# A change to a kernel

A Trainium2 kernel in Tile. Each change is traced through the code before it is run; then its result is given, and at the end why.

## The inputs

From the reference program:

~~~python
D_MODEL = 1024
BATCH = 1
SEQ = 256
DEPTH = 1
CHUNK = 64
GMLP_BLOCK = 128
GMLP_GROUPS = 4
GMLP_WIDTH = D_MODEL
GMLP_GROUP_DIM = GMLP_WIDTH // GMLP_GROUPS
SB_HEADS = 16
SB_HEAD_DIM = 64
SB_WIDTH = SB_HEADS * SB_HEAD_DIM
SB_QBLOCK = 128
D_FF = 2816
N_BRANCHES = 2
D_IN = 2 * GMLP_WIDTH + 3 * SB_WIDTH + N_BRANCHES * D_MODEL
EPS = 1e-6
DEPTH_2 = 2
N_HEADS = 16
HEAD_DIM = D_MODEL // N_HEADS
D_FF_2 = 4 * D_MODEL
N_A_LAYERS = DEPTH_2 // 2
N_B_LAYERS = DEPTH_2 - N_A_LAYERS
MOBA_BLOCK = 256
MOBA_TOPK = 3
MOBA_Q_CHUNK = 16
FOX_Q_BLOCK = 128
RMS_EPS = 1e-6
NEG_INF = -1e30
_drawn_inputs = setup_inputs
def setup_inputs(seed=0):
    out = dict(first_inputs(seed))
    for name, value in second_inputs(seed + 1).items():
        if name != "x":
            out[name + "_2"] = value
    return out
def setup_inputs(seed=0):
    import zlib
    import numpy as np
    out = dict(_drawn_inputs(seed))
    spreads = {}
    factors = {'b_gate': 5.164,
     'gmlp_ln_g': 4.17,
     'gmlp_ln_b': 3.738,
     'ff2_norm': 2.975,
     'attn_norm_2': 8.0,
     'kv_norm_2': 8.0,
     'mlp_norm_2': 3.553,
     'final_norm_2': 2.854}
    for name, (base, spread) in spreads.items():
        noise = np.random.default_rng([zlib.crc32(name.encode()), seed]).standard_normal(out[name].shape)
        drawn = base * np.exp(spread * noise) if base else spread * noise
        out[name] = __import__('jax').numpy.asarray(drawn.astype(out[name].dtype))
    for name, factor in factors.items():
        out[name] = (out[name] * factor).astype(out[name].dtype)
    return out
~~~

## The kernel

This version passes the check below. Parts that the changes do not touch are left out, as marked.

~~~python
from contextlib import ExitStack
import concourse.bass as bass
import concourse.tile as tile
from concourse import mybir
from concourse._compat import with_exitstack
F32 = mybir.dt.float32
F32R = mybir.dt.float32r
BF = mybir.dt.bfloat16
I32 = mybir.dt.int32
AF = mybir.ActivationFunctionType
OP = mybir.AluOpType
AX = mybir.AxisListType
D = 1024
T = 256
DFF = 2816
DFF2 = 4096
EPS = 1e-6
NEG = -1e30
RAW = 6
# ... lines 20 to 30 stand in the diff
def decoder_kernel(
    ctx: ExitStack,
    tc: tile.TileContext,
    x, ff1_norm, ff1_w_gate, ff1_w_up, ff1_w_down, mix_norm, w_in, b_gate, gmlp_ln_g, gmlp_ln_b,
    gmlp_w_s, gmlp_b_s, w_branch_a, w_branch_b, w_out, ff2_norm, ff2_w_gate, ff2_w_up,
    ff2_w_down, final_norm, attn_norm_2, moba_w_qkv_2, fox_w_q_2, w_o_2, kv_norm_2, w_kv_2,
    w_f_2, b_f_2, mlp_norm_2, w_up_2, w_down_2, final_norm_2,
    out,
):
    nc = tc.nc
    V, S, PE = nc.vector, nc.scalar, nc.tensor
    consts = ctx.enter_context(tc.tile_pool(name="consts", bufs=1))
    raws = ctx.enter_context(tc.tile_pool(name="raws", bufs=RAW))
    whis = ctx.enter_context(tc.tile_pool(name="whis", bufs=HI))
    wlos = ctx.enter_context(tc.tile_pool(name="wlos", bufs=LO))
# ... lines 46 to 59 stand in the diff
        return ap.rearrange("p (a b) -> p a b", a=2)
    def bc2(ap):
        return ap[:, None, :].to_broadcast([128, 2, T])
    halves, units, events, before, between = [], [], {}, {}, {}
    def at(u, fn, *a):
        events.setdefault(int(u), []).append((fn, a))
    def pre(u, fn, *a):
        before.setdefault(int(u), []).append((fn, a))
    def mid(u, fn, *a):
        between.setdefault(int(u), []).append((fn, a))
    def add(g):
        g.u0 = len(units)
        hs = []
        for k0 in range(0, g.ktiles, g.kph):
            hs.append(len(halves))
            halves.append((g, k0))
        n = len(hs) - g.stagger
        units.extend((g, [h]) for h in hs[:n])
        if g.stagger:
            units.append((g, hs[n:]))
        g.u1 = len(units) - 1
        return g
    raw_t, hi_t, lo_t = {}, {}, {}
# ... lines 83 to 89 left out
        t = raws.tile([128, g.kph, g.width], F32, name="raw", tag="raw")
        raw_t[h] = t
        off = 0
        for ap, c0, cols in g.srcs:
# ... lines 94 to 99 left out
    def split_hi(n):
        while state["hi"] <= min(n, len(halves) - 1):
            h = state["hi"]
            state["hi"] += 1
            hi_t[h] = whis.tile([128, 1024], F32R, name="whi", tag="whi")
            S.activation(hi_t[h], raw_t[h].rearrange("p k c -> p (k c)"), AF.Copy)
    def split_lo(n):
        while state["lo"] <= min(n, len(halves) - 1):
            h = state["lo"]
            state["lo"] += 1
            lo_t[h] = wlos.tile([128, 1024], F32R, name="wlo", tag="wlo")
            V.tensor_sub(lo_t[h], raw_t.pop(h).rearrange("p k c -> p (k c)"), raw32(hi_t[h]))
            issue_dma()
# ... lines 113 to 119 stand in the diff
            PE.matmul(dst, lhsT, rhs, start=not g.started[b], stop=stop, skip_group_check=True)
            g.started[b] = True
# ... lines 122 to 141 stand in the diff
                mm(b, g.ps[b], xh, hi_t[h][:, col:col + 512], False)
                mm(b, g.ps[b], xh, lo_t[h][:, col:col + 512], False)
            for ch in chs:
                col = kl * g.width + ch * 512
                b = tok * nch + ch
                mm(b, g.ps[b], xl, hi_t[h][:, col:col + 512], last)
        if g.tok:
# ... lines 149 to 174 left out
    ident = consts.tile([128, 128], F32)
    V.tensor_scalar(ident, jp, 0.0, None, op0=OP.is_equal)
# ... lines 177 to 179 left out
    def rows(ap, r, n, dst=gains):
# ... lines 181 to 188 left out
    G_FF1, G_MIX, G_FF2, G_FIN, G_AT, G_KV, G_MLP, G_BG = 0, 8, 16, 24, 32, 48, 56, 72
# ... lines 190 to 201 left out
        for dst, ap, pat in (
                (w_s, gmlp_w_s, [[128, 128], [128 * 128, 4], [1, 128]]),
                (bs_bc, gmlp_b_s, [[0, 128], [128, 4], [1, 128]]),
                (wf_raw, w_f_2, [[16, 128], [128 * 16, 8], [1, 16]]),
                (bf_col, b_f_2, [[1, 16], [1, 1]])):
            nc.sync.dma_start(dst, bass.AP(tensor=ap.tensor, offset=ap.offset, ap=pat))
    gcol = consts.tile([128, 128], F32)
    gfa = consts.tile([128, 8], F32)
    ones = consts.tile([128, 128], F32)
# ... lines 211 to 216 left out
    xT = consts.tile([128, 8, T], F32)
# ... lines 218 to 225 left out
    def late_consts():
# ... lines 227 to 234 left out
        V.tensor_scalar(dist[:, 0:128], dist[:, 256:384], 128.0, None, op0=OP.add)
        V.memset(maskA[:, 0:128], 0.0)
        V.tensor_scalar(maskA[:, 128:256], jp, 0.0, NEG, op0=OP.is_gt, op1=OP.mult)
        V.tensor_scalar(maskA[:, 256:384], jp, 0.0, NEG, op0=OP.is_gt, op1=OP.mult)
    def w_s_prep(ring):
        p = bank(ring)
        for g in range(4):
# ... lines 242 to 274 stand in the diff
            else:
                for j in range(2):
                    k = 2 * b + j
# ... lines 278 to 304 stand in the diff
        def d():
            r = R["r"]
            V.reciprocal(r, r)
            if not two:
                e(r)
# ... lines 310 to 316 stand in the diff
        def d3(ks):
            for k in ks:
                V.scalar_tensor_tensor(xT[:, k, :], xT[:, k, :], gcol[:, G_FIN + k:G_FIN + k + 1], R["r"],
                                       op0=OP.mult, op1=OP.mult)
        def e(r):
            R["bc"] = r
            if cols:
                rq = smalls.tile([128, T], F32, name="rq", tag="rq", bufs=1)
                V.tensor_scalar(rq, r, 0.125, None, op0=OP.mult)
# ... lines 326 to 342 stand in the diff
            pre(v + 4, d)
            for i in range(4):
                pre(v + 5 + i, d3, (2 * i, 2 * i + 1))
        else:
            pre(v + 1, d)
        if cols:
            at(v + 3, f)
    def colsof(base, i=0):
        return gcol[:, base + 8 * i:base + 8 * i + 8]
# ... lines 352 to 446 stand in the diff
        t, ch = divmod(b, 2)
        S.activation(cur["gv"][:, t, ch * 512:(ch + 1) * 512], gv.ps[b], AF.Gelu, scale=R["col"][:, t:t + 1])
# ... lines 449 to 457 stand in the diff
            t, g = divmod(i, 4)
            st = smalls.tile([128, 6], F32, name="st", tag="st", bufs=4)
            V.bn_stats(st, cur["gv"][:, t, g * 256:(g + 1) * 256])
            V.bn_aggr(mv[:, i, :], st)
        rs = smalls.tile([128, 8], F32, name="lnr", tag="lnr", bufs=1)
        S.activation(rs, mv[:, :, 1], AF.Sqrt, bias=eps, scale=1.0)
        V.reciprocal(rs, rs)
        lnp["mv"], lnp["rs"] = mv, rs
    def ln_apply(hf, t):
        for g in (2 * hf, 2 * hf + 1):
            i = 4 * t + g
            xg = cur["gv"][:, t, g * 256:(g + 1) * 256]
            V.tensor_scalar(xg, xg, lnp["mv"][:, i, 0:1], lnp["rs"][:, i:i + 1],
                            op0=OP.subtract, op1=OP.mult)
        c = slice(hf * 512, (hf + 1) * 512)
# ... lines 473 to 481 stand in the diff
                PE.matmul(p[:, (2 * j + n) * 128:(2 * j + n + 1) * 128],
# ... lines 483 to 506 stand in the diff
        cur.pop(("qk", gi), None)
        for i in range(2):
            t = v2(temp(name="qkt")[:, :512])
            V.tensor_mul(t, v2(g.ps[i]), bc2(R["q"] if i == 0 else R["bc"]))
            S.activation(qk[:, 2 * i], t, AF.Copy)
            ts.append(t)
        def b():
            for i in range(2):
                V.tensor_sub(qk[:, 2 * i + 1], ts[i], raw32(qk[:, 2 * i]))
            cur["qk", gi] = qk
# ... lines 517 to 522 left out
    def qkv_groups(ring, wq, q0, wk, k0, wv, v0, kin, slots, vslot, wait=0):
        def xin(k, nt):
            return hn_in(k, nt) if nt < 2 else kin(k, nt)
        qs = []
        def qk(gi):
            g = add(Group(ring, [(wq, q0 + 256 * gi, 256), (wk, k0 + 256 * gi, 256)], 8, xin))
            g.ev = max(g.u1, qs[0].u0 + wait + gi if qs else g.u0 + wait)
            at(g.ev, qk_evac, g.ev, g, gi, slots)
            qs.append(g)
        def vg(ch):
            g = add(Group(ring, [(wv, v0 + 512 * ch, 512)], 8, kin, tok=True))
            at(g.u1, v_evac, g, ch, vslot)
            vs.append(g)
        vs = []
        qk(0)
        qk(1)
        vg(0)
        qk(2)
        vg(1)
        qk(3)
        return qs, vs
    def pair_units(qs, vs, step, lag, first=1):
# ... lines 545 to 554 left out
    def pv(u, p, w, O, name):
        vv = cur["v"]
        for h in range(2):
            c = (2 * p + h) * 64
            PE.matmul(O[64 * h:64 * h + 64, 0:256], vv[:, 0, c:c + 64], w[:, h * 384:h * 384 + 256],
                      start=True, stop=False, skip_group_check=True)
        for h in range(2):
# ... lines 562 to 572 stand in the diff
            for h in range(2):
                rw = slice(64 * h, 64 * h + 64)
                PE.matmul(banks[h][:, c:c + n], left[i][rw, cl:cl + 128], right[j][rw, cr:cr + n],
                          start=start and i + j == 0, stop=i == 1, skip_group_check=True)
# ... lines 577 to 584 stand in the diff
        for h in range(2):
            PE.matmul(v2(hb[h])[:, :, 0:128], identb, maskS, start=False, stop=True, skip_group_check=True)
            V.tensor_scalar(a[:, h * 384:h * 384 + 384], hb[h][:, :384], 30.0, None, op0=OP.min)
        sb[p, "a"] = a
    def stick_2(p):
        a = sb[p, "a"]
        S.activation(a, a, AF.Exp)
        S.activation(a, a, AF.Ln, bias=one)
    def stick_2b(p):
        hb = sb[p]
# ... lines 595 to 604 left out
    def stick_3(p):
        hb = sb[p]
        w = temp(name="sw")
        for h in range(2):
            o = h * 384
            for i, s in enumerate(sb[p, "s"]):
                PE.matmul(hb[h][:, :384], tri, s[:, o:o + 384], start=False, stop=False, skip_group_check=True)
            for i, s in enumerate(sb[p, "s"]):
                PE.matmul(hb[h][:, 128:256], nones, s[:, o + 256:o + 384], start=False, stop=i == 1,
                          skip_group_check=True)
            S.activation(w[:, o:o + 384], hb[h][:, :384], AF.Exp)
# ... lines 616 to 630 stand in the diff
        at(u + 3, stick_3, p)
        at(u + 4, stick_4, u + 4, p)
    def brA_evac(g, i, b):
        n0 = 4 * i + 2 * b
        ga = cur["gate", 0][:, n0:n0 + 2, :]
        V.tensor_mul(ga, ga, v2(g.ps[b]))
    for i, g in enumerate(brA):
        for b in range(2):
# ... lines 639 to 669 stand in the diff
        mx = smalls.tile([128, 2, 2], F32, name="mx", tag="mx", bufs=3)
        for h in range(2):
            if ct is not None:
                PE.matmul(hb[h][:, 128:384], identb, maskF, start=False, stop=True, skip_group_check=True)
            ts = terms(2 * p + h)
            for j, (a, b) in enumerate(((0, 256), (256, 384))):
                V.tensor_tensor_reduce(s[:, h * 384 + a:h * 384 + b], hb[h][:, a:b], ts[j], scale=1.0,
# ... lines 677 to 684 left out
    def soft_2(p):
# ... lines 686 to 688 left out
        cols = ((0, 256), (256, 384), (384, 640), (640, 768))
# ... lines 690 to 697 left out
    def soft_3(p):
        hb = sb[p]
# ... lines 700 to 712 left out
    def moba_bias(h):
# ... lines 714 to 718 left out
            bt = cur["bias", 3] = consts.tile([128, 384], F32, name="bias15")
        V.scalar_tensor_tensor(bt, dist, -slopes[h], maskA, op0=OP.mult, op1=OP.add)
    def moba_terms(h):
        bt = cur["bias", h // 5][:, h % 5, :] if h < 15 else cur["bias", 3]
        return bt[:, :256], bt[:, 256:]
    def fox_terms(h):
        ncb = cur["ncb"][h // 8][:, h % 8, :]
        return ncb, ncb[:, :128]
    def soft_attention(qs, vs, ring, name, terms, first, ct=None):
        for p, u in enumerate(pair_units(qs, vs, 2, 2, first)):
            at(u, soft_1, ring, p, terms, ct)
            at(u, soft_2, p)
# ... lines 731 to 782 stand in the diff
        fx["p"] = p
    def fox_f2():
        fv, av = temp(name="f")[:16, :T], temp(name="fa")[:16, :T]
        V.tensor_mul(fv, fx["p"][:16, :T], R["bc"][:16, :])
        V.tensor_scalar(fv, fv, bf_col[:, 0:1], None, op0=OP.add)
        V.tensor_scalar(av, fv, -30.0, None, op0=OP.max)
        S.activation(av, av, AF.Exp, scale=-1.0)
        S.activation(av, av, AF.Ln, bias=one[:16])
# ... lines 791 to 793 left out
    def fox_f3():
        fv, av = fx["f"]
        cpad = fx["cpad"]
        V.scalar_tensor_tensor(fv, av, -1.0, fv, op0=OP.mult, op1=OP.min)
        V.tensor_tensor_scan(cpad[:16, :T], one[:16].to_broadcast([16, T]), fv, 0.0, OP.mult, OP.add)
        V.tensor_scalar(cpad[:16, T:512], cpad[:16, :T], -1.0, None, op0=OP.mult)
        ch, cl = temp(F32R, name="cph"), temp(F32R, name="cpl")
        split(ch[:, :T], cl[:, :T], cpad[:, T:512])
# ... lines 802 to 808 stand in the diff
        for t in range(2):
            V.tensor_copy(ct[:, 1 - t, :], p[:, t * 128:t * 128 + 16])
        cur["ct"] = ct
# ... lines 812 to 819 stand in the diff
                    PE.matmul(p[:, i * T:(i + 1) * T], sel[:, h, :], s[:, :T], start=c == 0, stop=c == 1,
                              skip_group_check=True)
            dst = cur["ncb"][b // 4][:, 2 * b % 8:2 * b % 8 + 2, :]
            S.activation(dst, v2(p), AF.Copy)
    u = qs[0].u0
    at(u, fox_f0)
    at(u + 2, fox_f1)
    pre(u + 5, S.preload_act_table_set, "natural_log_exp_and_others")
    pre(u + 5, fox_f2)
    pre(u + 7, fox_f3)
# ... lines 830 to 854 stand in the diff
        for t in range(2):
            sss.append(smalls.tile([128, 3], F32, name="ss", tag="ss", bufs=2))
            rs.append(smalls.tile([128, 1], F32, name="fr", tag="fr", bufs=2))
            V.memset(sss[t], 0.0)
        def add(t, hf, n=1):
            w = 512 // n
            for i in range(n):
                c = hf * 512 + i * w
                xh = fin["x"][:, t, c:c + w]
                V.tensor_add(xh, xh, last.ps[2 * t + hf][:, i * w:(i + 1) * w])
                S.activation(fin["sq"][:, c:c + w], xh, AF.Square, accum_out=sss[t][:, hf + i:hf + i + 1])
# ... lines 866 to 894 left out
    at(last.u1 - 3, S.preload_act_table, AF.Sqrt)
    at(last.u1, finish)
    issue_dma()
    load_x(256, 256)
    issue_dma()
    load_x(512, 512)
# ... lines 901 to 912 stand in the diff
        state["hi"] = state["lo"] = 1
        wh, wl = whis.tile([128, 1024], F32R, name="whi", tag="whi"), wlos.tile([128, 1024], F32R, name="wlo", tag="wlo")
# ... lines 915 to 925 stand in the diff
                PE.transpose(xps[b][:, j * T + t * 128:j * T + (t + 1) * 128],
                             x_in[:, t, k * 128:(k + 1) * 128], ident)
    def x_bank(b, whi=(), wlo=()):
        if b not in xps:
# ... lines 930 to 943 stand in the diff
    x_turn(0)
    PE.transpose(p[:, :128], gains0[:, :128], ident)
    V.tensor_copy(gcol[:, 0:8], p[:, 0:8])
    warm_up(6)
    x_bank(0, *first_half())
    issue_dma()
    x_bank(1)
    warm_up(6)
    def x_keep():
        for b in range(4):
            if b % 2:
# ... lines 955 to 961 stand in the diff
        PE.transpose(p[:, :128], gains, ident)
        V.tensor_copy(gcol[:, 8:128], p[:, 8:128])
        V.tensor_mul(gfa, gcol[:, G_FIN:G_FIN + 8], gcol[:, G_AT:G_AT + 8])
    at(2, load_consts)
    at(6, all_gains)
    for u in range(len(units)):
        for fn, a in before.get(u, []):
            fn(*a)
        split_hi(units[u][1][-1] + HI - 2)
        split_lo(units[u][1][-1] + LO - 2)
        for fn, a in between.get(u, []):
            fn(*a)
        unit_mm(u)
        for fn, a in events.get(u, []):
# ... lines 976 to 985 left out
def kernel(**inputs):
# ... lines 987 to 993 left out
    for name in _INS:
        a = _np.ascontiguousarray(inputs[name])
        arrays[f"in_{name}_dram"] = a
        args.append(nc.dram_tensor(f"in_{name}_dram", a.shape, _mybir.dt.from_np(a.dtype), kind="ExternalInput").ap())
    for i, (shape, dtype) in enumerate(_OUTS):
        dt = _mybir.dt.from_np(_np.dtype(dtype))
        args.append(nc.dram_tensor(f"out_{i}_dram", shape, dt, kind="ExternalOutput").ap())
# ... lines 1001 to 1005 left out
~~~

## The check

Each version is built for the chip and then run in the instruction-level simulator with its race detector on. The run must end, and the outputs must be finite and agree with the reference within bounds. A version can fail by a data race, a semaphore race, a deadlock, NaN or inf, wrong values, a read of memory that it has not written, or a refusal by the build. The simulator fills memory that was never written with NaN and refuses most reads of bytes that still belong to an earlier tile. Tile gives a tile its slot at its first write; tiles of one tag take their slots in the order in which the code first writes them, while other ready work may be reordered; a deadlock over slots is found when the kernel is built.

## Change 1, to the kernel above

~~~diff
--- before.py
+++ after.py
@@ -20,11 +20,11 @@
 HI = 5
 LO = 4
 class Group:
-    def __init__(self, ring, srcs, ktiles, xin, tok=False, stagger=0):
+    def __init__(self, ring, srcs, ktiles, xin, tok=False, stagger=0, wide=False):
         self.ring, self.srcs, self.ktiles, self.xin = ring, srcs, ktiles, xin
-        self.tok, self.stagger = tok, stagger
+        self.tok, self.stagger, self.wide = tok, stagger, wide
         self.width = sum(c for _, _, c in srcs)
-        self.banks = self.width // 256
+        self.banks = self.width // (128 if wide else 256)
         self.kph = 1024 // self.width
         self.ps = None
 @with_exitstack
@@ -46,14 +46,20 @@
     big = ctx.enter_context(tc.tile_pool(name="big", bufs=1))
     tmps = ctx.enter_context(tc.tile_pool(name="tmps", bufs=9))
     smalls = ctx.enter_context(tc.tile_pool(name="smalls", bufs=4))
-    psum = ctx.enter_context(tc.tile_pool(name="psum", bufs=4, space=bass.MemoryType.PSUM))
+    psum = ctx.enter_context(tc.tile_pool(name="psum", bufs=2, space=bass.MemoryType.PSUM))
     ctx.enter_context(tc.manual_schedule())
     def slot(i, shape, dt=F32, name="slot"):
         return big.tile(shape, dt, name=f"{name}{i}", tag=f"s{i}")
     def temp(dt=F32, name="tmp"):
         return tmps.tile([128, 768], dt, name=name, tag="tmp")
+    def banks2(ring):
+        return psum.tile([128, 2, 512], F32, name=f"ps{ring}", tag=f"ps{ring}")
     def bank(ring):
-        return psum.tile([128, 512], F32, name=f"ps{ring}", tag=f"ps{ring}")
+        return banks2(ring)[:, 0, :]
+    def flip(ring):
+        return {"A": "B", "B": "A"}[ring]
+    def both(ap):
+        return ap.rearrange("p a t -> p (a t)")
     def raw32(ap):
         return ap.bitcast(F32)
     def v2(ap):
@@ -113,7 +119,8 @@
     def unit_mm(u):
         g, hs = units[u]
         if g.ps is None:
-            g.ps = [bank(g.ring) for _ in range(g.banks)]
+            g.pairs = [banks2(g.ring) for _ in range(g.banks // 2)]
+            g.ps = [t[:, i, :] for t in g.pairs for i in range(2)]
             g.started = [False] * g.banks
         seq = [(h, kl) for h in hs for kl in range(g.kph)]
         def mm(b, dst, lhsT, rhs, stop):
@@ -122,20 +129,30 @@
         def ws(h, kl, b, parts=(0, 1, 2)):
             k = halves[h][1] + kl
             last = k == g.ktiles - 1
+            if g.wide:
+                col = kl * g.width + b * 128
+                wh, wl = hi_t[h][:, col:col + 128], lo_t[h][:, col:col + 128]
+                x = g.xin(k, b)
+                if len(parts) == 3:
+                    mm(b, g.ps[b][:, :T], wl, x[:, 0, :], False)
+                    mm(b, g.ps[b], wh, both(x), last)
+                for i in parts if len(parts) == 1 else ():
+                    mm(b, g.ps[b][:, T:] if i == 1 else g.ps[b][:, :T], wl if i == 2 else wh,
+                       x[:, int(i == 1), :], False)
+                return
             for j in range(2):
                 nt = 2 * b + j
                 col = kl * g.width + nt * 128
                 wh, wl = hi_t[h][:, col:col + 128], lo_t[h][:, col:col + 128]
-                xh, xl = g.xin(k, nt)
+                x = g.xin(k, nt)
                 dst = g.ps[b][:, j * T:(j + 1) * T]
                 for i in parts:
-                    mm(b, dst, wl if i == 2 else wh, xl if i == 1 else xh, last and j == 1 and i == 2)
+                    mm(b, dst, wl if i == 2 else wh, x[:, int(i == 1), :], last and j == 1 and i == 2)
         def tsm(h, kl, tok, chs):
             k = halves[h][1] + kl
             last = k == g.ktiles - 1
             nch = g.width // 512
-            xh, xl = g.xin(k, 0)
-            xh, xl = xh[:, tok * 128:(tok + 1) * 128], xl[:, tok * 128:(tok + 1) * 128]
+            xh, xl = (g.xin(k, 0)[:, i, tok * 128:(tok + 1) * 128] for i in range(2))
             for ch in chs:
                 col = kl * g.width + ch * 512
                 b = tok * nch + ch
@@ -242,33 +259,44 @@
             PE.transpose(p[:, g * 128:(g + 1) * 128], w_s[:, g, :], ident)
         V.tensor_copy(wmT, p.rearrange("p (g t) -> p g t", g=4))
         V.memset(wmT[64:128, :, 0:64], 0.0)
-    def hn_tiles():
-        return (big.tile([128, 8, T], F32R, name="hnh", tag="hnh"),
-                big.tile([128, 8, T], F32R, name="hnl", tag="hnl"))
-    def scaled(dst, src, cols, k):
-        hh, hl = dst
-        S.activation(hh[:, k, :], src, AF.Copy, scale=cols[:, k:k + 1])
-        V.scalar_tensor_tensor(hl[:, k, :], src, cols[:, k:k + 1], raw32(hh[:, k, :]),
-                               op0=OP.mult, op1=OP.subtract)
+    def hn_tile():
+        return [big.tile([128, 8, 2, T], F32R, name="hn", tag="hn")]
+    def part(ts, k, i, n=1):
+        per = 8 // len(ts) if len(ts) == 1 else 4
+        v = ts[k // per][:, k % per:k % per + n, i, :]
+        return v if n > 1 else v[:, 0, :]
+    def xpair(ts, k):
+        per = 8 // len(ts) if len(ts) == 1 else 4
+        return ts[k // per][:, k % per]
     def split(hi, lo, src):
         S.activation(hi, src, AF.Copy)
         V.tensor_sub(lo, src, raw32(hi))
-    def resid(g, alpha, outs, banks):
-        for b in banks:
-            xb = xT[:, 2 * b:2 * b + 2, :]
-            V.scalar_tensor_tensor(xb, v2(g.ps[b]), alpha, xb, op0=OP.mult, op1=OP.add)
-            for k in (2 * b, 2 * b + 1):
-                for (hh, _), cols in outs:
-                    S.activation(hh[:, k, :], xT[:, k, :], AF.Copy, scale=cols[:, k:k + 1])
-        for b in banks:
-            for k in (2 * b, 2 * b + 1):
-                for (hh, hl), cols in outs:
-                    V.scalar_tensor_tensor(hl[:, k, :], xT[:, k, :], cols[:, k:k + 1], raw32(hh[:, k, :]),
-                                           op0=OP.mult, op1=OP.subtract)
+    def gather(g, p, name="gs"):
+        t = v2(temp(name=name)[:, :512])
+        S.activation(t, g.pairs[p][:, :, T:], AF.Copy)
+        V.tensor_add(t, g.pairs[p][:, :, :T], t)
+        return t
+    def resid(g, p, n0, alpha, outs):
+        xb = xT[:, n0:n0 + 2, :]
+        if g.wide:
+            t = v2(temp(name="rs")[:, :512])
+            S.activation(t, g.pairs[p][:, :, T:], AF.Copy)
+            V.scalar_tensor_tensor(xb, t, alpha, xb, op0=OP.mult, op1=OP.add)
+            src = g.pairs[p][:, :, :T]
+        else:
+            src = v2(g.ps[p])
+        V.scalar_tensor_tensor(xb, src, alpha, xb, op0=OP.mult, op1=OP.add)
+        for k in (n0, n0 + 1):
+            for ts, cols in outs:
+                S.activation(part(ts, k, 0), xT[:, k, :], AF.Copy, scale=cols[:, k:k + 1])
+        for k in (n0, n0 + 1):
+            for ts, cols in outs:
+                V.scalar_tensor_tensor(part(ts, k, 1), xT[:, k, :], cols[:, k:k + 1], raw32(part(ts, k, 0)),
+                                       op0=OP.mult, op1=OP.subtract)
     R = {}
-    def squares(cols=None):
+    def squares(half, cols=None):
         sq = []
-        for b in range(4):
+        for b in (2 * half, 2 * half + 1):
             t = temp(name="sq")
             if cols is None:
                 S.activation(v2(t[:, :512]), xT[:, 2 * b:2 * b + 2, :], AF.Square)
@@ -278,27 +306,28 @@
                     S.activation(t[:, j * T:(j + 1) * T], xT[:, k, :], AF.Square, scale=cols[:, k:k + 1])
             sq.append(t[:, :512])
         return sq
-    def add_up(acc, sq):
-        V.tensor_add(sq[0], sq[0], sq[1])
-        V.tensor_add(sq[2], sq[2], sq[3])
-        V.tensor_add(sq[0], sq[0], sq[2])
-        V.tensor_add(acc, sq[0][:, :T], sq[0][:, T:])
-    def norm_at(u, ring, two=False, cols=False):
+    def norm_at(u, ring, two=False, cols=False, u0=None, fring=None):
         n = 512 if two else T
-        def a():
+        gains_of = (None, gcol[:, G_FIN:G_FIN + 8]) if two else (None,)
+        def a0():
             R.clear()
-            R["sq"] = squares()
             R["acc"] = smalls.tile([128, 2, T], F32, name="acc", tag="acc", bufs=1)
+            R["half"] = []
+            for c in gains_of:
+                sq = squares(0, c)
+                V.tensor_add(sq[0], sq[0], sq[1])
+                R["half"].append(sq[0])
+        def a1():
+            R["sq"] = [squares(1, c) for c in gains_of]
         def b():
-            add_up(R["acc"][:, 0, :], R["sq"])
-            if two:
-                R["sq"] = squares(gcol[:, G_FIN:G_FIN + 8])
-        def b2():
-            add_up(R["acc"][:, 1, :], R["sq"])
+            for i, (h, sq) in enumerate(zip(R["half"], R["sq"])):
+                V.tensor_add(sq[0], sq[0], sq[1])
+                V.tensor_add(h, h, sq[0])
+                V.tensor_add(R["acc"][:, i, :], h[:, :T], h[:, T:])
         def c():
             p = bank(ring)
             R["p"] = p
-            PE.matmul(p[:, :n], ones, R["acc"].rearrange("p a t -> p (a t)")[:, :n], start=True, stop=True)
+            PE.matmul(p[:, :n], ones, both(R["acc"])[:, :n], start=True, stop=True)
             r = smalls.tile([128, T], F32, name="rstd", tag="rstd", bufs=2)
             S.activation(r, p[:, :T], AF.Sqrt, bias=eps, scale=1.0 / D)
             R["r"] = r
@@ -310,7 +339,7 @@
         def d2():
             r = smalls.tile([128, T], F32, name="rstd2", tag="rstd", bufs=2)
             S.activation(r, R["p"][:, :T], AF.Copy, scale=EPS)
-            V.tensor_add(r, r, R["p"][:, T:])
+            V.tensor_add(r, r, R["p"][:, T:2 * T])
             S.activation(r, r, AF.Sqrt, bias=eps2, scale=1.0 / D)
             V.reciprocal(r, r)
             e(r)
@@ -326,17 +355,16 @@
                 R["q"] = rq
         def f():
             r = R["bc"]
-            p = bank(ring)
+            p = bank(fring or ring)
             for t in range(2):
                 PE.transpose(p[:, t * 128:(t + 1) * 128], r[:, t * 128:(t + 1) * 128], ident)
             rc = smalls.tile([128, 2], F32, name="rcol", tag="rcol", bufs=2)
             V.tensor_copy(rc, p[:, :T].rearrange("p (t c) -> p t c", t=2)[:, :, 0])
             R["col"] = rc
-        pre(u + 1, a)
-        pre(u + 2, b)
-        if two:
-            pre(u + 3, b2)
-        v = u + 4 if two else u + 3
+        pre(u if u0 is None else u0, a0)
+        pre(u + 1, a1)
+        mid(u + 1, b)
+        v = u + 3 if two else u + 2
         at(v, c)
         if two:
             pre(v + 1, d2)
@@ -352,95 +380,103 @@
     A, B = "A", "B"
     cur = {}
     def hn_in(k, nt):
-        return cur["hn"][0][:, k, :], cur["hn"][1][:, k, :]
+        return xpair(cur["hn"], k)
     def fixed_in(name):
         def f(k, nt):
-            h, l = cur[name]
-            assert (id(h), k) in ready, (name, k)
-            return h[k // 8][:, k % 8, :], l[k // 8][:, k % 8, :]
+            ts = cur[name]
+            assert (id(ts), k) in ready, (name, k)
+            return xpair(ts, k)
         return f
     ready = set()
-    def hidden(name, his, los):
+    def hidden(name, slots):
         def mk():
-            cur[name] = ([slot(i, [128, 8, T], F32R, name=name + "h") for i in his],
-                         [slot(i, [128, 8, T], F32R, name=name + "l") for i in los])
+            cur[name] = [slot(i, [128, 4, 2, T], F32R, name=name) for i in slots]
         return mk
-    def hid(name, nt):
-        h, l = cur[name]
-        return h[nt // 8][:, nt % 8:nt % 8 + 2, :], l[nt // 8][:, nt % 8:nt % 8 + 2, :]
-    def put_hidden(u, name, nt, src, fin=None):
-        hv, lv = hid(name, nt)
+    def put_hidden(u, name, nt, src):
+        ts = cur[name]
         def lo():
-            V.tensor_sub(lv, src, raw32(hv))
-            ready.update((id(cur[name][0]), nt + j) for j in range(2))
-        S.activation(hv, src, AF.Copy)
+            V.tensor_sub(part(ts, nt, 1, 2), src, raw32(part(ts, nt, 0, 2)))
+            ready.update((id(ts), nt + j) for j in range(2))
+        S.activation(part(ts, nt, 0, 2), src, AF.Copy)
         pre(u + 1, lo)
-    def swiglu_evac(u, g, n0, bg, bu, name):
-        r = bc2(R["bc"])
-        t, w = temp(name="gt"), temp(name="ut")
-        tv, uv = v2(t[:, :512]), v2(w[:, :512])
-        V.tensor_mul(tv, v2(g.ps[bg]), r)
-        V.tensor_mul(uv, v2(g.ps[bu]), r)
-        S.activation(tv, tv, AF.Silu)
-        def b():
-            V.tensor_mul(uv, uv, tv)
-            put_hidden(u + 1, name, n0, uv)
-        pre(u + 1, b)
-    def ffn(ring, name, wg, wu, wd, his, los):
-        other = {A: B, B: A}
+    def ffn(ring, name, wg, wu, wd, slots):
         r, first = ring, None
-        for i in range(6):
-            c0 = 512 * i
-            w = min(512, DFF - c0)
-            g = add(Group(r, [(wg, c0, w), (wu, c0, w)], 8, hn_in))
+        for i in range(DFF // 256):
+            g = add(Group(r, [(wg, 256 * i, 256), (wu, 256 * i, 256)], 8, hn_in, wide=True))
             if first is None:
                 first = g
-                at(g.u0, hidden(name, his, los))
-                norm_at(g.u0 or 2, other[r])
-            nb = g.banks // 2
-            for b in range(nb):
-                at(g.u1 + b, swiglu_evac, g.u1 + b, g, 4 * i + 2 * b, b, nb + b, name)
-            r = other[r]
-        return add(Group(r, [(wd, 0, D)], DFF // 128, fixed_in(name), stagger=2))
+                at(g.u0, hidden(name, slots))
+                norm_at(g.u0 or 1, flip(r), u0=None if g.u0 else 2)
+            def gate(g=g):
+                tv = g.gate = gather(g, 0, "gt")
+                V.tensor_mul(tv, tv, bc2(R["bc"]))
+                S.activation(tv, tv, AF.Silu)
+            def up(g=g):
+                uv = g.up = gather(g, 1, "ut")
+                V.tensor_mul(uv, uv, bc2(R["bc"]))
+            def prod(g=g, i=i):
+                V.tensor_mul(g.up, g.up, g.gate)
+                put_hidden(g.ev + 2, name, 2 * i, g.up)
+            g.ev = max(g.u1, 4)
+            at(g.ev, gate)
+            at(g.ev + 1, up)
+            pre(g.ev + 2, prod)
+            r = flip(r)
+        return down(r, wd, DFF // 128, fixed_in(name))
+    def down(r, w, ktiles, xin, stagger=2):
+        return [add(Group((r, flip(r))[i], [(w, 512 * i, 512)], ktiles, xin, stagger=i * stagger, wide=True))
+                for i in range(2)]
     g1, u1, d1 = ff1_w_gate[0], ff1_w_up[0], ff1_w_down[0]
-    ff1 = ffn(A, "ffa", g1, u1, d1, (1, 2, 3), (4, 5, 6))
-    def resid_to(g, alpha, bases):
-        def f():
-            outs = []
-            cur["hn"] = hn_tiles()
+    ff1 = ffn(A, "ffa", g1, u1, d1, (1, 2, 3, 4, 5, 6))
+    def resid_to(gs, alpha, bases, second=(8, 2)):
+        outs = []
+        def mk():
+            cur["hn"] = hn_tile()
             outs.append((cur["hn"], bases[0]()))
+        def mk2():
             if len(bases) > 1:
-                cur["hn2"] = (slot(6, [128, 8, T], F32R, name="kvh"), slot(7, [128, 8, T], F32R, name="kvl"))
+                cur["hn2"] = [slot(i, [128, 4, 2, T], F32R, name="kv") for i in second]
                 outs.append((cur["hn2"], bases[1]()))
-            resid(g, alpha, outs, (0, 1))
-            at(g.u1 + 1, resid, g, alpha, outs, (2, 3))
-        at(g.u1, f)
+        first = gs[0]
+        at(first.u1, mk)
+        at(first.u1, mk2)
+        for i in range(4):
+            g = gs[i // 2 if len(gs) > 1 else 0]
+            p = i % 2 if len(gs) > 1 else i
+            at(g.u1 + (p if len(gs) > 1 else i // 2), lambda g=g, p=p, i=i: resid(g, p, 2 * i, alpha, outs))
     resid_to(ff1, 0.5, [lambda: colsof(G_MIX)])
     win = w_in[0]
-    gates = [add(Group((B, A)[i], [(win, 5120 + i * D, D)], 8, hn_in)) for i in range(2)]
-    norm_at(gates[0].u0, A, cols=True)
+    r = flip(ff1[1].ring)
+    gates = []
+    for i in range(4):
+        gates.append(add(Group(r, [(win, 5120 + i * 512, 512)], 8, hn_in, wide=True)))
+        r = flip(r)
+    norm_at(gates[0].u0, flip(gates[0].ring), cols=True, fring=gates[0].ring)
     at(gates[0].u0 + 1, late_consts)
-    at(gates[0].u0 + 1, w_s_prep, A)
+    at(gates[0].u0 + 1, w_s_prep, flip(gates[0].ring))
     lnp = {}
     def ln_load():
         lnp["t"] = slot(2, [128, 2, D], name="lnp")
         for i, ap in enumerate((gmlp_ln_g, gmlp_ln_b)):
             S.dma_start(lnp["t"][:, i, :], bass.AP(tensor=ap.tensor, offset=ap.offset, ap=[[0, 128], [1, D]]))
     at(gates[0].u0 + 3, ln_load)
-    def gate_evac(g, i, b):
-        if b == 0:
+    def gate_evac(g, q, p):
+        i, nt = q // 2, 4 * (q % 2) + 2 * p
+        if nt == 0:
             cur["gate", i] = slot((0, 7)[i], [128, 8, T], name="gate")
-        t = temp(name="gl")
-        V.tensor_mul(v2(t[:, :512]), v2(g.ps[b]), bc2(R["bc"]))
+        t = gather(g, p, "gl")
+        V.tensor_mul(t, t, bc2(R["bc"]))
         for j in range(2):
-            nt = 2 * b + j
-            S.activation(cur["gate", i][:, nt, :], t[:, j * T:(j + 1) * T], AF.Sigmoid,
-                         bias=gcol[:, G_BG + 8 * i + nt:G_BG + 8 * i + nt + 1])
-    for i, g in enumerate(gates):
-        for b in range(4):
-            at(g.u1 + (b + 1) // 2, gate_evac, g, i, b)
-    gv = add(Group(B, [(win, D, D)], 8, hn_in, tok=True))
-    gu = add(Group(A, [(win, 0, D)], 8, hn_in))
+            S.activation(cur["gate", i][:, nt + j, :], t[:, j, :], AF.Sigmoid,
+                         bias=gcol[:, G_BG + 8 * i + nt + j:G_BG + 8 * i + nt + j + 1])
+    for q, g in enumerate(gates):
+        for p in range(2):
+            at(g.u1 + p, gate_evac, g, q, p)
+    gv = add(Group(r, [(win, D, D)], 8, hn_in, tok=True))
+    gu = []
+    for i in range(2):
+        r = flip(r)
+        gu.append(add(Group(r, [(win, 512 * i, 512)], 8, hn_in, wide=True)))
     def gv_evac(b):
         if b == 0:
             cur["gv"] = slot(8, [128, 2, D], name="gv")
@@ -449,9 +485,9 @@
     def gu_evac(b):
         if b == 0:
             cur["u"] = slot(1, [128, 8, T], name="u")
-        t = temp(name="ul")
-        V.tensor_mul(v2(t[:, :512]), v2(gu.ps[b]), bc2(R["bc"]))
-        S.activation(cur["u"][:, 2 * b:2 * b + 2, :], v2(t[:, :512]), AF.Gelu)
+        t = gather(gu[b // 2], b % 2, "ul")
+        V.tensor_mul(t, t, bc2(R["bc"]))
+        S.activation(cur["u"][:, 2 * b:2 * b + 2, :], t, AF.Gelu)
     def ln_stats():
         mv = smalls.tile([128, 8, 2], F32, name="mv", tag="mv", bufs=1)
         for i in range(8):
@@ -473,9 +509,11 @@
         xt = cur["gv"][:, t, c]
         V.tensor_mul(xt, xt, lnp["t"][:, 0, c])
         V.tensor_add(xt, xt, lnp["t"][:, 1, c])
+    SP = r
     def spatial_pe(b):
-        p = bank(A)
-        cur["sp", b] = p
+        if b % 2 == 0:
+            cur["sp"] = banks2(SP)
+        p = cur["sp", b] = cur["sp"][:, b % 2, :]
         for j in range(2):
             ct = 2 * b + j
             for n in range(2):
@@ -483,24 +521,24 @@
                           cur["gv"][:, n, ct * 128:(ct + 1) * 128], wmT[:, b, :], start=True, stop=True)
     def spatial_evac(u, b):
         if b == 0:
-            cur["ya"] = (slot(3, [128, 8, T], F32R, name="yah"), slot(4, [128, 8, T], F32R, name="yal"))
+            cur["ya"] = [slot(i, [128, 4, 2, T], F32R, name="ya") for i in (3, 4)]
         t = temp(name="sm")
         V.tensor_add(t[:, :512].rearrange("p (a b) -> p a b", a=4),
                      cur["sp", b].rearrange("p (a b) -> p a b", a=4),
                      bs_bc[:, b, None, :].to_broadcast([128, 4, 128]))
         V.tensor_mul(v2(t[:, :512]), v2(t[:, :512]), cur["u"][:, 2 * b:2 * b + 2, :])
-        yh, yl = (y[:, 2 * b:2 * b + 2, :] for y in cur["ya"])
+        yh, yl = (part(cur["ya"], 2 * b, i, 2) for i in range(2))
         S.activation(yh, v2(t[:, :512]), AF.Copy)
         mid(u, V.tensor_sub, yl, v2(t[:, :512]), raw32(yh))
     for b in range(4):
         at(gv.u1 + (b + 1) // 2, gv_evac, b)
-        at(gu.u1 + (b + 1) // 2, gu_evac, b)
+        at(gu[b // 2].u1 + b % 2, gu_evac, b)
     pre(gv.u1 + 4, ln_stats)
     for i in range(4):
         pre(gv.u1 + 5 + i, ln_apply, i // 2, i % 2)
     for b in range(4):
-        at(gu.u1 + 2 + b, spatial_pe, b)
-        pre(gu.u1 + 4 + b, spatial_evac, gu.u1 + 4 + b, b)
+        at(gu[1].u1 + 2 + b, spatial_pe, b)
+        pre(gu[1].u1 + 4 + b, spatial_evac, gu[1].u1 + 4 + b, b)
     def qk_evac(u, g, gi, slots):
         qk = slot(slots[gi % 2], [128, 4, 2, T], F32R, name="qk")
         ts = []
@@ -562,11 +600,11 @@
             c = (2 * p + h) * 64
             PE.matmul(O[64 * h:64 * h + 64, 128:256], vv[:, 1, c:c + 64], w[:, h * 384 + 256:h * 384 + 384],
                       start=False, stop=True, skip_group_check=True)
-        oh, ol = cur[name]
-        S.activation(oh[0][:, p, :], O[:, 0:256], AF.Copy)
+        ts = cur[name]
+        S.activation(part(ts, p, 0), O[:, 0:256], AF.Copy)
         def lo():
-            V.tensor_sub(ol[0][:, p, :], O[:, 0:256], raw32(oh[0][:, p, :]))
-            ready.add((id(oh), p))
+            V.tensor_sub(part(ts, p, 1), O[:, 0:256], raw32(part(ts, p, 0)))
+            ready.add((id(ts), p))
         pre(u + 1, lo)
     def scores(banks, c, n, left, right, cl, cr, start):
         for i, j in ((0, 0), (0, 1), (1, 0)):
@@ -577,8 +615,9 @@
     sb = {}
     def stick_1(ring, p):
         qh, ql, kh, kl = qk_of(p)
-        hb = [bank(ring), bank(ring)]
-        sb[p] = hb
+        hb = banks2(ring)
+        sb[p, "2"] = hb
+        sb[p] = hb = [hb[:, 0, :], hb[:, 1, :]]
         scores(hb, 0, 256, (kh, kl), (qh, ql), 0, 0, True)
         scores(hb, 256, 128, (kh, kl), (qh, ql), 128, 128, False)
         a = temp(name="za")
@@ -616,15 +655,16 @@
         sb[p, "w"] = w
     def stick_4(u, p):
         pv(u, p, sb[p, "w"], sb[p][0], "yb")
-    qs, vs = qkv_groups(B, win, 2048, win, 3072, win, 4096, hn_in, (6, 8), 5)
-    at(qs[0].u1, hidden("yb", (1,), (2,)))
-    brA = [add(Group(B, [(w_branch_a[0], 512 * i, 512)], 8,
-                     lambda k, nt: (cur["ya"][0][:, k, :], cur["ya"][1][:, k, :]))) for i in range(2)]
-    brB = add(Group(B, [(w_branch_b[0], 0, D)], 8, fixed_in("yb"), stagger=2))
+    QR = flip(SP)
+    qs, vs = qkv_groups(QR, win, 2048, win, 3072, win, 4096, hn_in, (6, 8), 5)
+    at(qs[0].u1, hidden("yb", (1, 2)))
+    brA = [add(Group(QR, [(w_branch_a[0], 512 * i, 512)], 8, lambda k, nt: xpair(cur["ya"], k)))
+           for i in range(2)]
+    brB = add(Group(QR, [(w_branch_b[0], 0, D)], 8, fixed_in("yb"), stagger=2))
     pus = pair_units(qs, vs, 3, 3, 10)
     at(pus[0], S.preload_act_table_set, "natural_log_exp_and_others")
     for p, u in enumerate(pus):
-        at(u, stick_1, A, p)
+        at(u, stick_1, SP, p)
         at(u, stick_2, p)
         pre(u + 1, stick_2b, p)
         pre(u + 2, stick_2c, p)
@@ -639,31 +679,32 @@
             at(g.u1, brA_evac, g, i, b)
     def brB_evac(banks):
         if banks[0] == 0:
-            cur["mg"] = ([slot(3, [128, 8, T], F32R, name="mgh")], [slot(4, [128, 8, T], F32R, name="mgl")])
+            cur["mg"] = [slot(i, [128, 4, 2, T], F32R, name="mg") for i in (3, 4)]
         ts = []
+        mg = cur["mg"]
         def lo(i):
             b = banks[i]
-            V.tensor_sub(hid("mg", 2 * b)[1], ts[i], raw32(hid("mg", 2 * b)[0]))
-            ready.update((id(cur["mg"][0]), 2 * b + j) for j in range(2))
+            V.tensor_sub(part(mg, 2 * b, 1, 2), ts[i], raw32(part(mg, 2 * b, 0, 2)))
+            ready.update((id(mg), 2 * b + j) for j in range(2))
         for i, b in enumerate(banks):
             tv = v2(temp(name="mt")[:, :512])
             V.tensor_mul(tv, cur["gate", 1][:, 2 * b:2 * b + 2, :], v2(brB.ps[b]))
             if i:
                 lo(i - 1)
             V.tensor_add(tv, tv, cur["gate", 0][:, 2 * b:2 * b + 2, :])
-            S.activation(hid("mg", 2 * b)[0], tv, AF.Copy)
+            S.activation(part(mg, 2 * b, 0, 2), tv, AF.Copy)
             ts.append(tv)
         lo(1)
     at(brB.u1, brB_evac, (0, 1))
     at(brB.u1 + 1, brB_evac, (2, 3))
-    wout = add(Group(A, [(w_out[0], 0, D)], 8, fixed_in("mg"), stagger=2))
+    wout = down(SP, w_out[0], 8, fixed_in("mg"))
     resid_to(wout, 1.0, [lambda: colsof(G_FF2)])
-    ff2 = ffn(B, "ffb", ff2_w_gate[0], ff2_w_up[0], ff2_w_down[0], (5, 6, 7), (8, 0, 1))
+    ff2 = ffn(flip(wout[1].ring), "ffb", ff2_w_gate[0], ff2_w_up[0], ff2_w_down[0], (5, 6, 7, 8, 0, 1))
     resid_to(ff2, 0.5, [lambda: gfa])
     def soft_1(ring, p, terms, ct=None):
         qh, ql, kh, kl = qk_of(p)
-        hb = [bank(ring), bank(ring)]
-        sb[p] = hb
+        hb = banks2(ring)
+        sb[p] = hb = [hb[:, 0, :], hb[:, 1, :]]
         scores(hb, 0, 256, (qh, ql), (kh, kl), 128, 0, True)
         scores(hb, 256, 128, (qh, ql), (kh, kl), 0, 0, False)
         s = temp(name="sc")
@@ -731,52 +772,53 @@
             (at if any(g.ev == u + 1 for g in qs) else mid)(u + 1, soft_2b, p)
             at(u + 2, soft_3, p)
             at(u + 3, soft_4, u + 3, p, name)
-    def mlp(ring, name, w, his, los):
-        other = {A: B, B: A}
+    def mlp(ring, name, w, slots):
         r = ring
-        for i in range(4):
-            g = add(Group(r, [(w, D * i, D)], 8, hn_in))
+        for i in range(8):
+            g = add(Group(r, [(w, 512 * i, 512)], 8, hn_in, wide=True))
             if i == 0:
-                at(g.u0, hidden(name, his, los))
-                norm_at(g.u0, other[r])
-            def evac(g=g, i=i, b=0):
-                t = temp(name="rl")
-                tv = v2(t[:, :512])
-                V.scalar_tensor_tensor(tv, v2(g.ps[b]), 0.0, bc2(R["bc"]), op0=OP.max, op1=OP.mult)
+                at(g.u0, hidden(name, slots))
+                norm_at(g.u0, flip(r))
+            def evac(g=g, i=i, p=0):
+                tv = gather(g, p, "rl")
+                V.scalar_tensor_tensor(tv, tv, 0.0, bc2(R["bc"]), op0=OP.max, op1=OP.mult)
                 S.activation(tv, tv, AF.Square)
-                pre(g.u1 + b + 1, put_hidden, g.u1 + b + 1, name, 8 * i + 2 * b, tv)
-            for b in range(4):
-                at(g.u1 + b, evac, g, i, b)
-            r = other[r]
+                pre(g.u1 + p + 1, put_hidden, g.u1 + p + 1, name, 4 * i + 2 * p, tv)
+            for p in range(2):
+                at(g.u1 + p, evac, g, i, p)
+            r = flip(r)
         return r
     for h in range(16):
-        at(ff2.u0 + 1 + h, moba_bias, h)
+        at(ff2[0].u0 - 43 + h, moba_bias, h)
     wqkv = moba_w_qkv_2[0]
-    qs, vs = qkv_groups(A, wqkv, 0, wqkv, D, wqkv, 2 * D, hn_in, (1, 7), 0, wait=7)
-    norm_at(qs[0].u0, B, two=True, cols=True)
-    at(qs[0].u1, hidden("oa", (8,), (5,)))
-    wo = add(Group(A, [(w_o_2[0], 0, D)], 8, fixed_in("oa"), stagger=2))
-    soft_attention(qs, vs, B, "oa", moba_terms, 8)
-    resid_to(wo, 1.0, [lambda: colsof(G_MLP)])
-    r = mlp(B, "ma", w_up_2[0], (2, 3, 4, 0), (1, 6, 7, 5))
-    dn = add(Group(r, [(w_down_2[0], 0, D)], 32, fixed_in("ma"), stagger=2))
+    r = flip(ff2[1].ring)
+    qs, vs = qkv_groups(r, wqkv, 0, wqkv, D, wqkv, 2 * D, hn_in, (1, 7), 0, wait=7)
+    norm_at(qs[0].u0, flip(r), two=True, cols=True)
+    at(qs[0].u1, hidden("oa", (8, 5)))
+    wo = add(Group(r, [(w_o_2[0], 0, D)], 8, fixed_in("oa"), stagger=2))
+    soft_attention(qs, vs, flip(r), "oa", moba_terms, 8)
+    resid_to([wo], 1.0, [lambda: colsof(G_MLP)])
+    r = mlp(flip(r), "ma", w_up_2[0], (2, 3, 4, 0, 1, 6, 7, 5))
+    dn = down(r, w_down_2[0], 32, fixed_in("ma"))
     resid_to(dn, 1.0, [lambda: colsof(G_AT, 1), lambda: colsof(G_KV)])
     def kv_in(k, nt):
-        return cur["hn2"][0][:, k, :], cur["hn2"][1][:, k, :]
-    qs, vs = qkv_groups(A, fox_w_q_2[0], 0, w_kv_2, 0, w_kv_2, D, kv_in, (0, 1), 8, wait=5)
-    norm_at(qs[0].u0, B, cols=True)
+        return xpair(cur["hn2"], k)
+    FR = flip(dn[1].ring)
+    FP = flip(FR)
+    qs, vs = qkv_groups(FR, fox_w_q_2[0], 0, w_kv_2, 0, w_kv_2, D, kv_in, (0, 1), 6, wait=5)
+    norm_at(qs[0].u0, FP, cols=True)
     fx = {}
     def fox_f0():
-        fx["wf"] = wf = slot(2, [128, 2, 8, 128], F32R, name="wf")
+        fx["wf"] = wf = slot(7, [128, 2, 8, 128], F32R, name="wf")
         nc.gpsimd.memset(raw32(wf), 0.0)
         split(wf[:, 0, :, 0:16], wf[:, 1, :, 0:16], wf_raw)
         fx["sel"] = sel = slot(3, [128, 16, 128], F32R, name="sel")
         V.tensor_copy(sel, ident[:, 0:16, None].to_broadcast([128, 16, 128]))
     def fox_f1():
         wf = fx["wf"]
-        p = bank(B)
+        p = bank(FP)
         for k in range(8):
-            h, l = kv_in(k, 0)
+            h, l = (kv_in(k, 0)[:, i, :] for i in range(2))
             PE.matmul(p[:, :T], wf[:, 0, k, :], h, start=k == 0, stop=False, skip_group_check=True)
             PE.matmul(p[:, :T], wf[:, 0, k, :], l, start=False, stop=False, skip_group_check=True)
             PE.matmul(p[:, :T], wf[:, 1, k, :], h, start=False, stop=k == 7, skip_group_check=True)
@@ -802,7 +844,7 @@
         fx["cc"] = (fx["sel"], ch, cl)
     def fox_f3b():
         cpad = fx["cpad"]
-        p = bank(B)
+        p = bank(FP)
         for t in range(2):
             PE.transpose(p[:, t * 128:(t + 1) * 128], cpad[:, t * 128:(t + 1) * 128], ident)
         ct = smalls.tile([128, 2, 16], F32, name="ct", tag="ct", bufs=1)
@@ -812,8 +854,9 @@
         cur["ncb"] = [slot(4, [128, 8, T], name="ncb"), slot(5, [128, 8, T], name="ncb")]
     def fox_f4(j):
         sel, ch, cl = fx["cc"]
+        p2 = banks2(FP)
         for b in range(2 * j, 2 * j + 2):
-            p = bank(B)
+            p = p2[:, b % 2, :]
             for i in range(2):
                 h = 2 * b + i
                 for c, s in enumerate((ch, cl)):
@@ -830,25 +873,25 @@
     at(u + 9, fox_f3b)
     for j in range(4):
         at(u + 9 + j, fox_f4, j)
-    at(u + 11, hidden("ob", (2,), (3,)))
-    wo = add(Group(A, [(w_o_2[1], 0, D)], 8, fixed_in("ob"), stagger=2))
-    soft_attention(qs, vs, B, "ob", fox_terms, 12, True)
-    resid_to(wo, 1.0, [lambda: colsof(G_MLP, 1)])
-    r = mlp(B, "mb", w_up_2[1], (8, 0, 1, 4), (5, 6, 7, 3))
+    at(u + 11, hidden("ob", (7, 3)))
+    wo = add(Group(FR, [(w_o_2[1], 0, D)], 8, fixed_in("ob"), stagger=2))
+    soft_attention(qs, vs, FP, "ob", fox_terms, 12, True)
+    resid_to([wo], 1.0, [lambda: colsof(G_MLP, 1)])
+    r = mlp(FP, "mb", w_up_2[1], (8, 0, 1, 4, 5, 6, 7, 3))
     last = add(Group(r, [(w_down_2[1], 0, D)], 32, fixed_in("mb"), tok=True, stagger=4))
     fin = {}
     def x_back():
         fin["x"] = slot(2, [128, 2, D], name="xtok")
-        fin["g"] = big.tile([128, D], F32, name="fing", tag="hnh")
-        fin["sq"] = big.tile([128, D], F32, name="finsq", tag="hnl")
+        gs = big.tile([128, 2, D], F32, name="fings", tag="hn")
+        fin["g"], fin["sq"] = gs[:, 0, :], gs[:, 1, :]
         S.dma_start(fin["g"], bass.AP(tensor=final_norm_2.tensor, offset=final_norm_2.offset,
                                       ap=[[0, 128], [1, D]]))
-        for b in range(4):
-            t, hf = divmod(b, 2)
-            p = bank(A)
-            for k in range(4):
-                PE.transpose(p[:, k * 128:(k + 1) * 128], xT[:, hf * 4 + k, t * 128:(t + 1) * 128], ident)
-            V.tensor_copy(fin["x"][:, t, hf * 512:(hf + 1) * 512], p)
+        for t in range(2):
+            p = banks2(flip(last.ring))
+            for hf in range(2):
+                for k in range(4):
+                    PE.transpose(p[:, hf, k * 128:(k + 1) * 128], xT[:, hf * 4 + k, t * 128:(t + 1) * 128], ident)
+            V.tensor_copy(fin["x"][:, t, :], both(p))
     at(last.u0 + 6, x_back)
     def finish():
         sss, rs, ys = [], [], {}
@@ -901,12 +944,12 @@
     for _ in range(RAW - 2):
         issue_dma()
     S.preload_act_table(AF.Copy)
-    p = bank(A)
-    warm = bank(A)
+    warm2 = banks2(A)
+    p, warm = warm2[:, 0, :], warm2[:, 1, :]
     def warm_up(n):
         for _ in range(n):
             PE.transpose(warm[:, :128], ident, ident)
-    cur["hn"] = hn_tiles()
+    cur["hn"] = hn_tile()
     xps = {}
     def first_half():
         g = halves[0][0]
@@ -915,11 +958,13 @@
         hi_t[0], lo_t[0] = wh, wl
         wh, wl = (t.rearrange("p (k c) -> p k c", c=g.width) for t in (wh, wl))
         w = raw_t.pop(0)
-        parts = [slice(i * 256, i * 256 + 256) for i in range(g.banks)]
+        parts = [slice(i * 128, i * 128 + 128) for i in range(g.banks)]
         return ([lambda c=c: S.activation(wh[:, :, c], w[:, :, c], AF.Copy) for c in parts],
                 [lambda c=c: V.tensor_sub(wl[:, :, c], w[:, :, c], raw32(wh[:, :, c])) for c in parts])
     def x_turn(b):
-        xps[b] = bank(B)
+        if b % 2 == 0:
+            xps["2"] = banks2(B)
+        xps[b] = xps["2"][:, b % 2, :]
         for t in range(2):
             for j in range(2):
                 k = 2 * b + j
@@ -930,14 +975,14 @@
             x_turn(b)
         p = xps[b]
         for j in range(2):
-            S.activation(cur["hn"][0][:, 2 * b + j, :], p[:, j * T:(j + 1) * T], AF.Copy,
+            S.activation(part(cur["hn"], 2 * b + j, 0), p[:, j * T:(j + 1) * T], AF.Copy,
                          scale=gcol[:, 2 * b + j:2 * b + j + 1])
         for fn in whi:
             fn()
         for j in range(2):
             k = 2 * b + j
-            V.scalar_tensor_tensor(cur["hn"][1][:, k, :], p[:, j * T:(j + 1) * T], gcol[:, k:k + 1],
-                                   raw32(cur["hn"][0][:, k, :]), op0=OP.mult, op1=OP.subtract)
+            V.scalar_tensor_tensor(part(cur["hn"], k, 1), p[:, j * T:(j + 1) * T], gcol[:, k:k + 1],
+                                   raw32(part(cur["hn"], k, 0)), op0=OP.mult, op1=OP.subtract)
         for fn in wlo:
             fn()
     warm_up(10)
@@ -955,7 +1000,7 @@
                 V.tensor_copy(xT[:, 2 * b:2 * b + 2, :], v2(xps[b]))
             else:
                 S.activation(xT[:, 2 * b:2 * b + 2, :], v2(xps[b]), AF.Copy)
-    for i, fn in ((2, x_keep), (2, lambda: x_bank(3)), (1, lambda: x_bank(2))):
+    for i, fn in ((1, x_keep), (1, lambda: x_bank(3)), (0, lambda: x_bank(2))):
         events.setdefault(i, []).insert(0, (fn, ()))
     def all_gains():
         p = bank(B)
~~~

### Trace

1. The diff, in order.
 - `Group` gains `wide`: `banks = width // 128`, so 4 banks for width 512.
 - PSUM pool: `bufs=2`, tags psA and psB, each tile `[128, 2, 512]` F32. `bank(ring)` now returns half of such a tile.
 - `unit_mm` and `ws`: pairs, wide matmuls of N=512, wide results in halves `[:T]` and `[T:]`.
 - `hn` is one `[128, 8, 2, T]` tile; `hidden` slots are `[128, 4, 2, T]`; `part` and `xpair` index them.
 - `gather`, `resid`, `squares` and `norm_at` are rescheduled.
 - `ffn`: 11 groups of 256+256 columns. `down`, the gates, `gu` and `mlp` are split into 512-column groups.
 - Ring names become computed; the kv, wf, v and ob slots move; `x_back` and the start-up use pairs.

2. PSUM space. A tile is 2 × 2 KiB per partition, two per tag, two tags: 8 banks of 8. It fits, but each ring now has only two allocations. A single `bank(B)` takes half of ring B.

3. Wide arithmetic. `mm(b, g.ps[b][:, :T], wl, x[:, 0, :], False)` opens the bank with start, clearing its written-bits and writing columns 0..255. `mm(b, g.ps[b], wh, both(x), last)` then adds to 0..255 and overwrites 256..511, whose bits are clear (the Trainium skill's PSUM page gives this per-column rule). Result: `[:T]` = wl·xh + wh·xh, `[T:]` = wh·xl. `gather` sums the halves, reading one PSUM operand per instruction. `both(x)` is contiguous, 512 columns, one bank. Sound. Would a two-element `parts` issue nothing? The callers in lines 149-174 are left out, so this is not guessed at.

4. Hidden indexing. `ffa` has 6 slots, 22 k-tiles, `per = 4`. Trip i=0 writes k 0,1 in tile 0; i=5 writes k 10,11 in tile 2 at 2,3; i=10 writes k 20,21 in tile 5 at 0,1. No pair crosses a tile. Each tile is 4·2·256·4 = 8192 bytes, like the earlier `[128, 8, T]`. Closed.

5. `resid` against the next group. The second down group ends at U; the gates begin at U+1. Pairs 2 and 3 are written at events U and U+1. Gate unit U+1 reads k 0,1, U+2 reads k 2,3, U+3 reads k 4,5, U+4 reads k 6,7. k 6,7 are written at event U+1. `a0` at pre(U+1) reads `xT` k 0..3 and `a1` at pre(U+2) reads k 4..7, after their writes.

6. Does `hn2` in slots (8, 2) destroy `ma` while the second half of `dn` reads it? `mk2` runs at first.u1, but the slot is taken at the first write. `resid` for k 0..3 writes the slot 8 tile. The slot 2 tile is first written for k 4,5 at the second group's u1, after that group's matmuls over `ma` tile 0. Closed.

7. Norm bank in the gates. `c` is at u0+2 on the flip ring, whose next group starts at u0+4. `f` is at u0+5 on `fring`, the ring of gates[0], whose pairs are evacuated at u0+3 and u0+4 and next needed at u0+8. Both fit between groups.

8. Start-up, ring A. `warm2` takes one psA tile; group 0 takes two at unit 0. The last accesses to `warm2` are the `warm_up(6)` transposes and the `gcol` copy before unit 0, so no wait points forwards.

9. Start-up, ring B, with the new unit numbers. An `ffn` group has width 512, `kph = 1024 // 512 = 2`, 8 k-tiles, hence 4 halves and 4 units. Group 0 (A) is units 0..3, group 1 (B) units 4..7, group 2 (A) units 8..11. Before, width 1024 gave `kph = 1`, so group 1 began at unit 8.
 psB tiles in order of first write:
 - the x pair for banks 0,1 (before unit 0);
 - the x pair for banks 2,3 (`x_bank(2)` at event 0); both are last read by `x_keep` at event 1;
 - the `norm_at(1, B, u0=2)` tile, `c` at v = 3, read by the Sqrt in the same event;
 - group 1's two pairs at unit 4, from `g.pairs = [banks2(g.ring) for _ in range(g.banks // 2)]`.
 These all follow releases.

10. What else uses ring B there? `at(6, all_gains)` is unchanged, and its body starts with `p = bank(B)` and writes `PE.transpose(p[:, :128], gains, ident)`. Event 6 falls after `unit_mm(6)` and before `unit_mm(7)`. Group 1 then holds both psB slots: pair 0 (gate) and pair 1 (up).
 When are they released? `g.ev = max(g.u1, 4)` = 7; `at(g.ev, gate)` gathers pair 0 at event 7 and `at(g.ev + 1, up)` gathers pair 1 at event 8. Those reads need unit 7's matmuls of k 6,7.

11. Is the cycle real? The `all_gains` transpose waits for a psB slot. The earliest release is the gather of pair 0, which waits for unit 7's matmuls. Those are issued on PE after the transpose, and the Trainium skill's TensorE page says matmuls start and complete in program order, only weight loads being pulled ahead; a transpose is itself a matmul there. So the transpose waits on matmuls behind it. A scheduler moving unit 7's ready matmuls ahead of the transpose could break the cycle, but the kernel enters `tc.manual_schedule()`, whose name points to the written order being kept; its definition is not printed.

12. Could group 1 hold only one slot at unit 6? That needs one pair unwritten during units 4..6. Each unit covers new k-tiles for every bank of an unstaggered group, and unit 7 covers only k 6,7, so both pairs must have been written. The unit loop itself is left out, but the accumulation over 8 k-tiles requires it. In the earlier version event 6 lay inside group 0 on ring A, with B idle until unit 8, so this conflict is new.

13. Remaining places. `ffn` group 0 evacuates at event 4, and `R["bc"]` comes from `pre(4)`, which is earlier. x chunks: `x_bank(2)` writes k 4,5 at event 0 for unit 2, and `x_bank(3)` writes k 6,7 at event 1 for unit 3. `gu[1]` on SP is evacuated at u1 and u1+1, and spatial starts at u1+2. `moba_bias` now starts one unit into `ff2`; that FFN's hidden slots are 5, 6, 7, 8, 0, 1. The bias slot numbers are in left-out lines, so nothing is claimed. `fings` is 8 KiB in the 16 KiB `hn` tag.

14. Weighing. The arithmetic, slot reuse and norm timing hold as far as printed. The fault is `at(6, all_gains)` asking for a third psB tile while group 1 keeps both until event 7. It is met early and does not depend on data. The one escape is reordering of PE work despite the manual schedule. The forecast is a deadlock over PSUM slots, found at build.

Verdict before the run: it deadlocks (chance of passing: 10 in 100).

### Result

The version deadlocked.

~~~text
DeadlockException: Deadlock detected!
Tile psB_450 (needed by I-451, InstMatmult from kernel.py::1007) is waiting for a slot of tag 'psB' (without tag= or offset=, a tile's tag is its name) of pool 'psum' (bufs=2); all of that tag's slots are held by psB_375, psB_376.
Tile raw_459 (needed by I-460, InstDMACopy from kernel.py::101) is waiting for a slot of tag 'raw' (without tag= or offset=, a tile's tag is its name) of pool 'raws' (bufs=6); all of that tag's slots are held by raw_254, raw_307, raw_344, raw_372, raw_402, raw_431.
If the tiles on a line above must be live at the same time, raise bufs= for their tag or give some of them another tag.
  line 1046, in kernel: with _tile.TileContext(nc) as tc:
~~~

## Trying a fix

Steps 10 to 12 found this: psB_450 is the tile of `all_gains`, psB_375 and psB_376 are group 1's pairs. The raw_459 line is likely a consequence. The call needs an event with a free ring-B slot; event 9 is after both gathers and before group 3.

~~~diff
--- before.py
+++ after.py
@@ -1009,5 +1009,5 @@
         V.tensor_mul(gfa, gcol[:, G_FIN:G_FIN + 8], gcol[:, G_AT:G_AT + 8])
     at(2, load_consts)
-    at(6, all_gains)
+    at(9, all_gains)
     for u in range(len(units)):
         for fn, a in before.get(u, []):
~~~

Group 1 releases its pairs at events 7 and 8, and group 3 first writes ring B at unit 12, so the transpose and the `gcol` copy at event 9 wait for nothing behind them. The late columns of `gcol` are first needed when `ff1` ends, far later, and no tile is added. The risk is a second fault in the reworked schedule or in left-out lines, such as the staggered wide groups; a walk of the printed ring and slot orders found none. Chance of passing: 77 in 100.

The patched version passed the check.

The run confirms that `all_gains` at event 9 finds a free ring-B slot and that no second fault stood behind it; the patched version was not run on a chip. The patch cures the fault for the check. It gives up nothing of the change and adds no tile, but fills the late columns of `gcol` three events later, well before `resid` reads them. Event 3 looks possible too, though no run tested it.

## Why change 1 failed

The deciding rule: where the written order of an engine is kept, as here under `tc.manual_schedule()`, a request for a tile of a PSUM tag whose slots are all held deadlocks when the release of every holder needs work that is queued behind the request on the same engine. It rests on the two slots of `bufs=2` and on the order of the code, which `tc.manual_schedule()` keeps on TensorE. Before the change, group 1 began at unit 8, so no group held ring B at event 6.

On a chip. The build stops while the instructions are being ordered, so no program exists and nothing reaches a chip.

The trace in hindsight. The forecast was right. Step 10 decided it, with the unit arithmetic of step 9. Step 12 says of the earlier version "with B idle until unit 8"; the true fact is that ring B was still used by `x_bank` at events 1 and 2 and by the norm's matmul at event 5, though no group held it at event 6. Step 13 says that "`moba_bias` now starts one unit into `ff2`"; `ff2[0]` is the first down group, and the changed line `at(ff2[0].u0 - 43 + h, moba_bias, h)` starts it 43 units before that group, which is one unit into the 44 gate and up units of that FFN. The result settles step 11's doubt, since no reordering broke the cycle, and bears out step 12's reading that both pairs were held. Step 3 (callers of `ws`), step 12 (the unit loop) and step 13 (bias slots) touched left-out lines; step 11 read `tc.manual_schedule()` by its name. The pass of the patched version fits the steps that found the rest sound.

To carry over. When a change shortens groups or halves the slots of a PSUM tag, recompute the unit span of each group and check every fixed-number event, such as `at(6, all_gains)`, for a tile request on a ring whose group is still accumulating at that unit.
